# A change to a kernel

A Trainium2 kernel in raw Bass. Each change is traced through the code before it is run; then its result is given, and at the end why.

## The inputs

From the reference program:

~~~python
D_MODEL = 1024
BATCH = 1
SEQ = 512
DEPTH = 1
DEC_BATCH = 8
DEC_SEQ = 8
PAST_LEN = 256
PAGE_SIZE = 128
N_HEADS = 8
N_KV = 2
GROUP = N_HEADS // N_KV
HEAD_DIM = 64
ATTN_W = N_HEADS * HEAD_DIM
KV_W = N_KV * HEAD_DIM
CMP_LEN = 32
CMP_STRIDE = 16
SEL_LEN = 64
N_SEL = 8
WINDOW = 512
Q_BLOCK = 128
FORCE_BONUS = 1000.0
CONV_CH = D_MODEL // 2
CONV_WIDTH = 31
D_FF = 2816
FFN_CONV_WIDTH = 3
IN_W = ATTN_W + 6 * KV_W + 3 * N_HEADS + 2 * CONV_CH + 2 * D_MODEL
EPS = 1e-6
NEG = -1e30
TINY = 1e-30
kernel_name = "nsa_conformer_gated_hybrid_step"
~~~

The reference program's inputs, by name, type and shape:

~~~text
x_prompt: float32 [1, 512, 1024]
x_sample: float32 [8, 8, 1024]
cache_kv: float32 [1, 20, 128, 4, 2, 64]
state_kv_win: float32 [1, 8, 256, 2, 2, 64]
state_conv: float32 [1, 8, 30, 512]
state_ffn: float32 [1, 8, 2, 5632]
page_table: int32 [8, 2]
norm_mix_pre: float32 [1, 1024]
norm_mix_post: float32 [1, 1024]
norm_ffn_pre: float32 [1, 1024]
norm_ffn_post: float32 [1, 1024]
w_in: float32 [1, 1024, 4376]
w_phi_k: float32 [1, 2048, 64]
b_phi_k: float32 [1, 64]
w_phi_v: float32 [1, 2048, 64]
b_phi_v: float32 [1, 64]
w_attn_out: float32 [1, 512, 1024]
conv_w: float32 [1, 31, 512]
conv_b: float32 [1, 512]
conv_ln_g: float32 [1, 512]
conv_ln_b: float32 [1, 512]
w_conv_out: float32 [1, 512, 1024]
w_out: float32 [1, 1024, 1024]
w_up: float32 [1, 1024, 5632]
ffn_conv_w: float32 [1, 3, 5632]
ffn_conv_b: float32 [1, 5632]
w_down: float32 [1, 2816, 1024]
~~~

## The kernel

This version passes the check below. Parts that the changes do not touch are left out, as marked.

~~~python
from contextlib import ExitStack
import concourse.bass as bass
from concourse import mybir
F32 = mybir.dt.float32
F32R = mybir.dt.float32r
BF16 = mybir.dt.bfloat16
I32 = mybir.dt.int32
ALU = mybir.AluOpType
ACT = mybir.ActivationFunctionType
AX = mybir.AxisListType
P = 128
D = 1024
KT = D // P
SEQ = 512
DB, DT = 8, 8
NS = DB * DT
NT = SEQ + NS
TT = 5
HALF = NT // 2
PAST = 256
PAGE = 128
NPG = DB * PAST // PAGE
HEADS, KVH, G, HD = 8, 2, 4, 64
CL, CS = 32, 16
NCP = (SEQ - CL) // CS + 1
NCS = (PAST + DT - CL) // CS + 1
CC_T = SEQ + DB * PAST
NCALL = (CC_T - CL) // CS + 1
CH = 512
CT = CH // P
CW = 31
HIST = CW - 1
SB_S = HIST + DT
EXT = HIST + SEQ + DB * SB_S
FF = 2816
FT = FF // P
FW = 3
UEXT = 2 + SEQ + DB * (2 + DT)
CEXT = UEXT - 2
EPS = 1e-6
NEG = -1e30
TINY = 1e-30
OFF_KV = 512
OFF_GATE = OFF_KV + 6 * 128
OFF_GLU = OFF_GATE + 24
OFF_MRG = OFF_GLU + 2 * CH
IN_W = OFF_MRG + 2 * D
ROWS = [P] * 4 + [NS]
P_FW = 0
P_CW = P_FW + FW * 2 * FT
P_FB = P_CW + CW * CT
P_CB = P_FB + 2 * FT
P_GPRE = P_CB + CT
P_GFFN = P_GPRE + KT
P_LNG = P_GFFN + KT
P_LNB = P_LNG + CT
P_ALL = P_LNB + CT
S_GLU = 0
S_KV = S_GLU + 2 * CT
S_Q = S_KV + 6
S_GATE = S_Q + 4
S_G1 = S_GATE + 1
S_MRG = S_G1 + KT
S_OUT = S_MRG + 2 * KT
S_UP = S_OUT + KT
S_DOWN = S_UP + 2 * FT
S_END = S_DOWN + FT
MRG_DMAS = [1, 3]
KV_SLOT = (2, 3, 0, 4, 1, 5)
S_CMP_K = S_KV + 1
S_CST = S_KV + 4
S_TOK = S_Q
LN_MEAN, LN_XC, LN_SQ, LN_VAR, LN_TAKE = (49, 55), (50, 56), (51, 57), (61, 63), (62, 64)
SEQ_GROUPS = [(0, 3), (3, 3), (6, 2)]
AHEAD = 1
def slot_dmas(s):
    if S_Q <= s < S_GATE:
        return 2
    if S_MRG <= s < S_OUT:
        return MRG_DMAS[(s - S_MRG) % 2]
    if s == S_OUT + 1:
        return MRG_DMAS[1]
    return 1
def raw_value(s):
    return 16 * sum(slot_dmas(x) for x in range(s % 2, s + 1, 2))
UNITS = [(i, r, g, c) for i in (3, 2, 1, 0) for r in range(G) for c in (1, 2) for g in range(KVH)]
UNITS += [(4 + hf, 0, g, c) for hf in range(2) for c in (0, 1, 2) for g in range(KVH)]
NU = len(UNITS)
NPAIR = NU // 2
LAST = [max(n for n, u in enumerate(UNITS) if u[0] == q) for q in range(6)]
LN_ROOT, LN_NORM, LN_SWISH = NU, NU, NU + 4
FIRST = [min(n for n, u in enumerate(UNITS) if u[0] == q) for q in range(6)]
def place(q):
    return 3 - q if q < 4 else q
def width(n):
    q, _, _, c = UNITS[n]
    return (q + 1) * P if q < 4 else (DB * NCS if c == 0 else PAST + NS)
def build_layer(nc, x_prompt, x_sample, cache_kv, state_kv_win, state_conv, state_ffn, page_table,
# ... lines 99 to 104 left out
    with ctx:
        base = (nc.sbuf_base + 63) // 32 * 32
        def at(name, shape, dt, col):
            return nc.alloc_sbuf_tensor_at(name, shape, dt, offset=base + 4 * col)
        A = 0
        B = A + 2 * KT * NT
        C = B + 6 * 1024
        DD = C + 4 * NT
        E = DD + 6 * NT
        FV = E + TT * 768
        GK = FV + NPG * P
        H = GK + 2 * DB * PAST
        I = H + NPG * P
        J = I + 4096 + 2 * CC_T + 2 * 768
        K = J + CT * EXT + CT * NT + 8
# ... lines 120 to 132 left out
        gT = at("gT", [24, NT], F32, DD + 2 * NT)
# ... lines 134 to 136 left out
        phi = at("phi", [P, CL, P], F32, I)
        cc = at("cc", [P, 2, CS, CC_T // CS], F32, I + 4096)
        page = at("page", [P, 2, 768], F32, I + 4096 + 2 * CC_T)
        cst = at("cst", [P, 3, CH], F32, I + 4096 + 2 * CC_T)
# ... lines 141 to 152 left out
        ext = at("ext", [P, CT, EXT], F32, J)
        YC = J + CT * EXT + 8
# ... lines 155 to 186 left out
        def small(name, shape, dt=F32):
            cols = 1
            for d in shape[1:]:
                cols *= d
            if dt == BF16:
                cols = (cols + 1) // 2
            t = at(name, shape, dt, used[0])
            used[0] += (cols + 7) // 8 * 8
            return t
        ident = small("ident", [P, P])
# ... lines 197 to 230 left out
        ps = ctx.enter_context(nc.psum_tensor("ps", [P, 8, 512], F32))
        pf = ps[:, :, :].rearrange("p b n -> p (b n)")
        LO = 512 - HALF
        def pair(q, a=0, b=NT, m=P):
            return pf[0:m, 1024 * q + LO + a:1024 * q + LO + b]
        def sem(name):
            return ctx.enter_context(nc.semaphore(name))
# ... lines 238 to 240 left out
        slot_used = sem("slot_used")
# ... lines 242 to 245 left out
        bphi_in = sem("bphi_in")
        page_in = [sem("page_in0"), sem("page_in1")]
        phi_in = sem("phi_in")
        pool_init = sem("pool_init")
        const_ok = sem("const_ok")
        par_t = sem("par_t")
        par_ok = sem("par_ok")
# ... lines 253 to 267 left out
        past_ev = sem("past_ev")
# ... lines 269 to 280 left out
        gt_ok = sem("gt_ok")
# ... lines 282 to 284 left out
        ktok_t = sem("ktok_t")
        ktok_ok = sem("ktok_ok")
        cst_t = sem("cst_t")
        cst_ok = sem("cst_ok")
        cst_out = sem("cst_out")
        kv_out = sem("kv_out")
        win_out = sem("win_out")
        cmp_mm = sem("cmp_mm")
        cmp_ok = sem("cmp_ok")
# ... lines 294 to 395 left out
        def zps(i):
            q = 1024 * (i % 3)
            return pf[:, q:q + KT * ROWS[i]].rearrange("p (k t) -> p k t", t=ROWS[i])
        def mrg_step(b):
            return sum(MRG_DMAS[j % 2] for j in range(4) if (S_MRG + j) % 2 == b)
        def mrg_raw(j):
            return raw_value(S_MRG + j)
        def tap(c, l, part):
            w = par[:, P_CW + l * CT + c:P_CW + l * CT + c + 1]
            if part == 0:
                return w, ext[:, c, l:l + SEQ], yc[:, c, 0:SEQ]
            return (w, ext[:, c, HIST + SEQ:EXT].rearrange("p (b t) -> p b t", t=SB_S)[:, :, l:l + DT],
                    yc[:, c, SEQ:NT].rearrange("p (b t) -> p b t", t=DT))
        block = ctx.enter_context(nc.Block())
        @block.sync
        def _(sp):
            for i in range(4):
                sp.dma_start(x[:, i, :], x_prompt[0, i * P:(i + 1) * P, :]).then_inc(x_in[i], 16)
            sp.dma_start(x[0:NS, 4, :], xs_v).then_inc(x_in[4], 16)
            def ring_free(s):
                sp.wait_ge(hi_done, s - 1)
                sp.wait_ge(lo_done, s - 1)
            def col_tile(s, v, c0, n=P):
                if s >= 2:
                    ring_free(s)
                dst = rawk[:, s % 2] if n == P else raw[:, s % 2, 0:KT * n].rearrange("p (k n) -> p k n", n=n)
                sp.dma_start(dst, v[:, :, c0:c0 + n]).then_inc(raw_in[s % 2], 16)
            for c in range(CT):
                col_tile(S_GLU + 2 * c, w_in_v, OFF_GLU + CH + c * P)
# ... lines 425 to 432 left out
                    sp.dma_start(rawk[:, s % 2, :, g * HD:(g + 1) * HD], w_in_v[:, :, c0:c0 + HD])\
                      .then_inc(raw_in[s % 2], 16)
            col_tile(S_GATE, w_in_v, OFF_GATE, 24)
            for m in range(KT):
                col_tile(S_G1 + m, w_in_v, OFF_MRG + D + m * P)
            with sp.Fori(0, KT // 2) as i:
                for j in range(4):
                    b = (S_MRG + j) % 2
                    c1 = sp.snap((2 * i + j // 2 + 1) * P + (OFF_MRG if j % 2 == 0 else 0))
                    split = sp.snap(4 * i + (S_MRG + j - 1))
                    sp.wait_ge(lo_done, split)
                    if j % 2 == 0:
                        sp.dma_start(rawk[:, b], w_in_v[:, :, bass.ds(c1 - P, P)]).then_inc(raw_in[b], 16)
                    else:
                        for g in range(KVH):
                            sp.dma_start(rawk[g * HD:(g + 1) * HD, b, 0:G], w_ao_v[g, :, :, bass.ds(c1 - P, P)])\
                              .then_inc(raw_in[b], 16)
                        sp.dma_start(rawk[:, b, G:KT], w_co_v[:, :, bass.ds(c1 - P, P)]).then_inc(raw_in[b], 16)
            for half in range(2):
                for kc in range(KT // 2):
# ... lines 453 to 460 left out
            with sp.Fori(0, FT) as i:
                for j in range(2):
                    b = (S_UP + j) % 2
                    c1 = sp.snap((i + 1) * P + j * FF)
                    split = sp.snap(2 * i + (S_UP + j - 1))
                    sp.wait_ge(lo_done, split)
                    sp.dma_start(rawk[:, b], w_up_v[:, :, bass.ds(c1 - P, P)]).then_inc(raw_in[b], 16)
            for half in range(2):
                for kc in range(FT // 2):
# ... lines 470 to 473 left out
            for i in range(TT):
                sp.wait_ge(y_ok, i + 1)
                dst = y_prompt[0, i * P:(i + 1) * P, :] if i < 4 else ys_v
                sp.dma_start(dst, x1[0:ROWS[i], i, :]).then_inc(y_out, 16)
            sp.wait_ge(y_out, 16 * TT)
        @block.gpsimd
        def _(pool):
# ... lines 481 to 484 left out
            def fill(t, v):
                pool.wait_ge(pool_init, init[0])
                nc.gpsimd.memset(t, v).then_inc(pool_init, 1)
                init[0] += 1
            def select(t, op, fillv, b0, pattern, cm):
                pool.wait_ge(pool_init, init[0])
                nc.gpsimd.affine_select(out=t, in_=t, compare_op=op, fill=fillv, base=b0, pattern=pattern,
                                        channel_multiplier=cm).then_inc(pool_init, 1)
                init[0] += 1
            fill(ident[:, :], 0.0)
            select(ident[:, :], ALU.not_equal, 1.0, 0, [[-1, P]], 1)
            pool.wait_ge(pool_init, init[0])
            nc.gpsimd.tensor_copy(identb[:, :], ident[:, :]).then_inc(const_ok, 1)
            pool.wait_ge(ptab_in, 16)
            def load_page(n):
                if n >= 2:
                    pool.wait_ge(past_t, n - 1)
                    pool.wait_ge(vcopy, 2 * (n - 1))
                pg = pool.value_load(ptab[0:1, n:n + 1], min_val=0, max_val=cache_kv.shape[1] - 1)
                pool.dma_start(page[:, n % 2, 0:512], cache_v[bass.ds(pg, 1)].rearrange("a t n -> (a t) n"))\
                    .then_inc(page_in[n % 2], 16)
                pool.dma_start(page[:, n % 2, 512:768], swin_v[n]).then_inc(page_in[n % 2], 16)
            load_page(0)
            load_page(1)
# ... lines 509 to 532 left out
            nc.gpsimd.memset(mean_w[:, :], 1.0 / CH).then_inc(const_ok, 1)
            def load_phi(w):
                for g in range(KVH):
                    pool.dma_start(phi[g * HD:(g + 1) * HD, :, g * HD:(g + 1) * HD],
                                   w[0].rearrange("(l h) e -> h l e", h=HD)).then_inc(phi_in, 16)
            load_phi(w_phi_k)
            for g in range(KVH):
                for q, b in enumerate((b_phi_k, b_phi_v)):
                    pool.dma_start(bphi[g * HD:(g + 1) * HD, q:q + 1], b[0].unsqueeze(1)).then_inc(bphi_in, 16)
            for n in range(NPG):
                pool.wait_ge(page_in[n % 2], 32 * (n // 2 + 1))
                nc.gpsimd.tensor_copy(vsel[:, n, :], page[:, n % 2, 384:512]).then_inc(vcopy, 1)
                nc.gpsimd.tensor_copy(vwin[:, n, :], page[:, n % 2, 640:768]).then_inc(vcopy, 1)
                if n + 2 < NPG:
                    load_page(n + 2)
# ... lines 548 to 550 left out
                pool.wait_ge(kv_ok, j + 1)
                nc.gpsimd.tensor_copy(cc[:, j, :, 0:SEQ // CS],
                                      kvT[:, KV_SLOT[j], 0:SEQ].rearrange("p (a s) -> p s a", s=CS)).then_inc(cc_ok, 1)
            pool.wait_ge(cmp_mm, 1)
            load_phi(w_phi_v)
            for l in range(1, CW):
                pool.wait_ge(conv_prod, 2 * (l + 1))
                if l > 1:
# ... lines 559 to 574 left out
            for i in range(TT):
                src = x_prompt[0, i * P:(i + 1) * P, :] if i < 4 else xs_v
                pool.dma_start(x1[0:ROWS[i], i, :], src).then_inc(x1_in, 16)
            pool.wait_ge(slot_used, S_OUT)
            pool.wait_ge(kv_out, 16 * (4 * 2 + 1 + DB))
            pool.dma_start(sf[:, :], state_ffn[0].rearrange("b t f -> (b t) f")).then_inc(sf_in, 16)
# ... lines 581 to 598 left out
            pool.wait_ge(kv_out, 16 * (4 * 2 + 1 + DB))
            pool.wait_ge(cst_out, 16 * (1 + DB))
            pool.wait_ge(ffn_out, 32)
        @block.scalar
        def _(act):
# ... lines 604 to 615 left out
            def hi(s):
                act.wait_ge(raw_in[s % 2], raw_value(s))
                if s >= 2:
                    act.wait_ge(slot_used, s - 1)
                n = KT * 24 if s == S_GATE else 1024
                nc.scalar.copy(wh[:, s % 2, 0:n], raw[:, s % 2, 0:n]).then_inc(hi_done, 1)
            def z_high(i):
                m = ROWS[i]
                act.wait_ge(z_full, i + 1)
                nc.scalar.copy(zh[:, :, i * P:i * P + m], zps(i)).then_inc(zhi_ok, 1)
            act.wait_ge(rs_step, 1)
            nc.scalar.activation(ss[:, 0:1], ss[:, 0:1], ACT.Sqrt).then_inc(root_on, 1)
# ... lines 628 to 651 left out
            def cmp_bias(j):
                dst = (kcmp, vcmpT)[j]
                act.wait_ge(cmp_mm, j + 1)
                bk = 4
                nc.scalar.activation(dst[:, 0:NCP], ps[:, bk, 0:NCP], ACT.Identity, bias=bphi[:, j:j + 1])\
                    .then_inc(cmp_ok, 1)
                nc.scalar.activation(
                    dst[:, NCP:].rearrange("p (b n) -> p b n", n=NCS),
                    ps[:, bk, SEQ // CS:SEQ // CS + DB * PAST // CS].rearrange("p (b n) -> p b n", b=DB)[:, :, 0:NCS],
                    ACT.Identity, bias=bphi[:, j:j + 1]).then_inc(cmp_ok, 1)
            def state_rows_out():
                act.wait_ge(vcopy, 2 * NPG)
                act.wait_ge(cst_t, 1)
                nc.scalar.copy(cst[96:96 + HIST, 2, :], ps[0:HIST, 5, :]).then_inc(cst_ok, 1)
                for q, (_, nb) in enumerate(SEQ_GROUPS):
                    act.wait_ge(cst_t, q + 2)
                    nc.scalar.copy(cst[0:nb * SB_S, q, :], ps[0:nb * SB_S, (6, 7, 4)[q], :]).then_inc(cst_ok, 1)
                act.wait_ge(cst_ok, 4)
                act.dma_start(conv_prompt[0, 0], cst[96:96 + HIST, 2, :]).then_inc(cst_out, 16)
                for b in range(DB):
                    r0 = (b % 3) * SB_S + DT
                    act.dma_start(conv_sample[0, b], cst[r0:r0 + HIST, b // 3, :]).then_inc(cst_out, 16)
            def kv_rows(i):
                act.wait_ge(ktok_t, i + 1)
                b0 = (6 if i < 4 else 4) * 512
                nc.scalar.copy(ktok[0:ROWS[i], i, :], pf[0:ROWS[i], b0:b0 + 768]).then_inc(ktok_ok, 1)
            def kv_rows_out(i):
                act.wait_ge(ktok_ok, i + 1)
                act.dma_start(kvp_v[i * P:(i + 1) * P, :], ktok[:, i, 0:512]).then_inc(kv_out, 16)
                act.dma_start(winp_v[i * P:(i + 1) * P, :], ktok[:, i, 512:768]).then_inc(kv_out, 16)
            def conv_products(l0, l1):
                for l in range(l0, l1):
                    if l == 0:
                        act.wait_ge(hist_ok, 2 * CT)
                        act.wait_ge(glu_p, CT)
                        act.wait_ge(glu_ok, CT)
                    if l >= 4:
                        act.wait_ge(conv_3, l - 3)
                    for part in range(2):
                        w, src, dst = tap(CT - 1, l, part)
                        if l == 0:
                            nc.scalar.activation(dst, src, ACT.Identity, bias=par[:, P_CB + CT - 1:P_CB + CT],
                                                 scale=w).then_inc(conv_prod, 1)
                            continue
                        prod = cprod[:, l % 3, 0:SEQ] if part == 0 \
                            else cprod[:, l % 3, SEQ:NT].rearrange("p (b t) -> p b t", t=DT)
                        nc.scalar.activation(prod, src, ACT.Copy, scale=w).then_inc(conv_prod, 1)
            def cmp_exp(i):
                act.wait_ge(ce_in, i + 1)
                if i >= 1:
                    act.wait_ge(pc_ok, i)
                nc.scalar.activation(se[:, :, :], sc[:, :, :], ACT.Exp).then_inc(ce_ok, 1)
            for s in range(S_MRG):
                act.wait_ge(slot_used, s + 1)
                if s < S_MRG - 1:
                    hi(s + 2)
                e = s
                if s < S_KV:
                    if s % 2 == 0:
                        act.wait_ge(glu_p, s // 2)
                        act.wait_ge(glu_ok, s // 2)
                        nc.scalar.activation(sg[:, :], pair(e % 2), ACT.Sigmoid).then_inc(sg_ok, 1)
                elif s < S_Q:
                    nc.scalar.copy(kvT[:, KV_SLOT[s - S_KV], :], pair(e % 2)).then_inc(kv_ok, 1)
                elif s < S_GATE:
                    nc.scalar.mul(qT[:, s - S_Q, :], pair(e % 2), HD ** -0.5).then_inc(q_ok, 1)
                elif s == S_GATE:
                    nc.scalar.activation(gT[:, :], pair(e % 2, m=24), ACT.Sigmoid).then_inc(gt_ok, 1)
                else:
                    nc.scalar.activation(g1[:, s - S_G1, :], pair(e % 2), ACT.Sigmoid).then_inc(g1_ok, 1)
                if s == S_Q + 2:
                    cmp_bias(1)
                if s == S_CMP_K + 1:
                    act.wait_ge(bphi_in, 64)
                    cmp_bias(0)
                if S_CMP_K < s < S_MRG:
                    n = S_MRG - 1 - S_CMP_K
                    conv_products(CW * (s - S_CMP_K - 1) // n, CW * (s - S_CMP_K) // n)
                if s == S_CST:
                    state_rows_out()
                if s >= S_TOK and s < S_GATE:
                    kv_rows(s - S_TOK)
                    if s > S_TOK:
                        kv_rows_out(s - S_TOK - 1)
                if s == S_GATE - 1:
                    kv_rows(TT - 1)
                    kv_rows_out(TT - 2)
            act.wait_ge(q_ok, G)
            nc.scalar.copy(qs[:, :, :].rearrange("p h (b r t) -> p (h b) r t", r=G, t=DT),
                           qT[:, :, SEQ:NT].rearrange("p r (b t) -> p b r t", t=DT)).then_inc(qs_ok, 1)
            act.wait_ge(mid_t, 1)
            nc.scalar.copy(gtok[:, 0:4, :], ps[:, 5, 0:96].rearrange("p (i c) -> p i c", c=24)).then_inc(gtok_ok, 1)
            nc.scalar.copy(gtok[0:NS, 4, :], ps[0:NS, 5, 96:120]).then_inc(gtok_ok, 1)
            act.wait_ge(cst_out, 16 * (1 + DB))
            cmp_exp(0)
            act.wait_ge(conv_3, CW - 1)
            for n in range(NU + 7):
# ... lines 749 to 755 left out
                if 0 <= m < NU and m % 2:
# ... lines 757 to 760 left out
                    if q < 4:
                        nc.scalar.copy(pT_at[m % 4][:, 0:width(m)], ps[:, 4 + m % 2, 0:width(m)]).then_inc(pt_odd, 1)
                    elif c == 0:
                        nc.scalar.copy(pT_at[m % 4][0:DB * NCS, 0:P], ps[0:DB * NCS, 4 + m % 2, 0:P])\
                            .then_inc(pt_odd, 1)
                    else:
                        nc.scalar.copy(pT_at[m % 4][:, 0:PAST], ps[:, 4 + m % 2, 0:PAST]).then_inc(pt_half, 1)
                        nc.scalar.copy(pT_at[m % 4][0:NS, PAST:PAST + P], ps[0:NS, 4 + m % 2, PAST:PAST + P])\
                            .then_inc(pt_odd, 1)
                if n == 2:
                    act.wait_ge(vc_t, 1)
                    nc.scalar.copy(vcp[:, :], ps[0:NCP, 6, 256:256 + P]).then_inc(vc_ok, 1)
                    nc.scalar.copy(vcs[:, :], ps[0:DB * NCS, 6, 384:384 + P]).then_inc(vc_ok, 1)
                if n == 4:
                    hi(S_MRG + 1)
                if n == 5:
                    act.wait_ge(ktok_ok, TT)
                    act.dma_start(kvs_v, ktok[0:NS, TT - 1, 0:512]).then_inc(kv_out, 16)
                if 6 <= n < 6 + DB:
# ... lines 780 to 823 left out
            def square(i, half, s_end, junk_i, done):
                if half == 1 and i < TT - 1:
                    act.wait_ge(o_tile if s_end == S_UP else d_tile, i + 1)
                else:
                    act.wait_ge(slot_used, s_end)
                m = ROWS[i]
                nc.scalar.activation(junk_i[0:m], ps[0:m, (half * TT + i) % 8, :], ACT.Square,
                                     accum_out=ssh[0:m, half, i:i + 1]).then_inc(done, 1)
# ... lines 832 to 874 left out
            for kc in range(FT // 2):
                hi(S_DOWN + kc + 2)
                for q in range(2 * kc, min(2 * kc + 2, 11)):
                    act.wait_ge(ul_t, q + 1)
                    nc.scalar.copy(ustage[:, q * 512:(q + 1) * 512], ps[0:18, 5 + q % 3, :]).then_inc(ul_ev, 1)
            act.wait_ge(ffn_out, 32)
            act.wait_ge(gp2_in, 16)
            def root4(i):
                act.wait_ge(rs4_step, 2 * i + 2)
                m = ROWS[i]
                nc.scalar.activation(rstd[0:m, i:i + 1], ss[0:m, i:i + 1], ACT.Sqrt).then_inc(rs4, 1)
# ... lines 886 to 897 left out
        def _(dve):
            def lo(s):
                dve.wait_ge(hi_done, s + 1)
                n = KT * 24 if s == S_GATE else 1024
                nc.vector.tensor_tensor(wl[:, s % 2, 0:n], raw[:, s % 2, 0:n], wh[:, s % 2, 0:n].bitcast(F32),
                                        ALU.subtract).then_inc(lo_done, 1)
# ... lines 904 to 906 left out
            nc.vector.memset(ss[:, :], 0.0).then_inc(rs_step, 1)
            nc.vector.memset(ext[:, :, 0:HIST], 0.0).then_inc(ext0, 1)
            def z_low(i):
                m = ROWS[i]
                dve.wait_ge(zhi_ok, i + 1)
                nc.vector.tensor_tensor(zl[:, :, i * P:i * P + m], zps(i), zh[:, :, i * P:i * P + m].bitcast(F32),
                                        ALU.subtract).then_inc(z_ok, 1)
# ... lines 914 to 938 left out
            for hf in range(2):
                dve.wait_ge(scv_t, hf + 1)
                for c in range(CT):
                    b0 = HIST + SEQ + 4 * hf * SB_S
                    nc.vector.tensor_copy(
                        ext[:, c, b0:b0 + 4 * SB_S].rearrange("p (b t) -> p b t", t=SB_S)[:, :, 0:HIST],
                        ps[:, 4 + hf, c * 120:(c + 1) * 120].rearrange("p (b t) -> p b t", t=HIST)).then_inc(hist_ok, 1)
            def past(n):
                dve.wait_ge(past_t, n + 1)
                bk = 4 + n % 4
                a0 = (SEQ + n * P) // CS
                for j in range(2):
                    nc.vector.tensor_copy(cc[:, j, :, a0:a0 + P // CS],
                                          ps[:, bk, j * P:(j + 1) * P].rearrange("p (a s) -> p s a", s=CS))\
                        .then_inc(past_ev, 1)
                nc.vector.tensor_copy(kpast[:, :, n * P:(n + 1) * P],
                                      ps[:, bk, 256:512].rearrange("p (j t) -> p j t", j=2)).then_inc(past_ev, 1)
            def conv_taps(done, tiles, l0, l1):
                for l in range(l0, l1):
                    for part in range(2):
                        for n, c in enumerate(tiles):
                            w, src, dst = tap(c, l, part)
                            if l == 0:
                                if part == 0 and n == 0:
                                    dve.wait_ge(hist_ok, 2 * CT)
                                    dve.wait_ge(ext0, 1)
                                    dve.wait_ge(glu_p, tiles[-1] + 1)
                                    dve.wait_ge(glu_ok, tiles[-1] + 1)
                                nc.vector.tensor_scalar(dst, src, w, par[:, P_CB + c:P_CB + c + 1], ALU.mult,
                                                        ALU.add).then_inc(done, 1)
                            else:
                                dve.wait_ge(done, (2 * (l - 1) + part) * len(tiles) + n + 1)
                                nc.vector.scalar_tensor_tensor(dst, src, w, dst, ALU.mult, ALU.add)\
                                    .then_inc(done, 1)
            cstep = [0]
            def link(ins):
                cstep[0] += 1
                ins.then_inc(cs_step, 1)
                dve.wait_ge(cs_step, cstep[0])
            def cmp_soft(i):
                dve.wait_ge(cs_full, i + 1)
                link(nc.vector.tensor_tensor(
                    sc[:, :, :], ps[:, 7, 0:HEADS * 32].rearrange("p (h n) -> p h n", n=32)[:, :, 0:NCP],
                    cneg[:, 3 - i, :].unsqueeze(1).broadcast_to([P, HEADS, NCP]), ALU.add))
                link(nc.vector.tensor_reduce(cmax[:, :], sc[:, :, :], AX.X, ALU.max))
                nc.vector.tensor_tensor(sc[:, :, :], sc[:, :, :],
                                        cmax[:, :].unsqueeze(2).broadcast_to([P, HEADS, NCP]),
                                        ALU.subtract).then_inc(ce_in, 1)
# ... lines 987 to 999 left out
            def cmp_turn(i, hf):
                dve.wait_ge(pct_full, 2 * i + hf + 1)
                if i >= 2:
                    dve.wait_ge(pv_done, LAST[3 - (i - 2)] + 1)
                nc.vector.tensor_copy(pcT[:, i % 2, 4 * hf:4 * hf + 4, :].rearrange("p h t -> p (h t)"),
                                      ps[0:NCP, 7, :]).then_inc(pct_ok, 1)
            for s in range(S_MRG):
                if s < S_MRG - 1:
                    lo(s + 2)
                e = s
                if s < S_KV:
                    past(2 * s)
                    past(2 * s + 1)
                    if s % 2:
                        c = s // 2
                        dve.wait_ge(sg_ok, c + 1)
                        dve.wait_ge(slot_used, s + 1)
                        nc.vector.tensor_tensor(ext[:, c, HIST:HIST + SEQ], sg[:, 0:SEQ], pair(e % 2, 0, SEQ),
                                                ALU.mult).then_inc(glu_p, 1)
# ... lines 1019 to 1024 left out
                    s0 = S_GLU + 2 * (tiles[-1] + 1)
                    if s0 <= s < S_MRG:
                        conv_taps(done, tiles, CW * (s - s0) // (S_MRG - s0), CW * (s + 1 - s0) // (S_MRG - s0))
                if s == S_GATE:
                    dve.wait_ge(cst_out, 16 * (1 + DB))
                    cmp_soft(0)
            dve.wait_ge(gtok_ok, 2)
# ... lines 1032 to 1145 left out
            def gained(i, half, sq, out, gain, done):
                dve.wait_ge(sq, half * TT + i + 1)
                m = ROWS[i]
                cols = slice(half * 512, (half + 1) * 512)
                nc.vector.tensor_tensor(out[0:m, i, cols], ps[0:m, (half * TT + i) % 8, :], gain[0:m, cols],
                                        ALU.mult).then_inc(done, 1)
            def first_half(sq, pre):
                dve.wait_ge(sq, TT)
                nc.vector.tensor_scalar(ssh[:, 0, 0:4], ssh[:, 0, 0:4], 1.0 / D, EPS, ALU.mult, ALU.add)\
                    .then_inc(pre, 1)
                nc.vector.tensor_scalar(ssh[0:NS, 0, 4:5], ssh[0:NS, 0, 4:5], 1.0 / D, EPS, ALU.mult, ALU.add)\
                    .then_inc(pre, 1)
            def mean_square(i, sq, pre, step):
                m = ROWS[i]
                dve.wait_ge(sq, TT + i + 1)
                dve.wait_ge(pre, 2)
                nc.vector.scalar_tensor_tensor(ss[0:m, i:i + 1], ssh[0:m, 1, i:i + 1], 1.0 / D, ssh[0:m, 0, i:i + 1],
                                               ALU.mult, ALU.add).then_inc(step, 1)
                dve.wait_ge(step, 2 * i + 1)
                nc.vector.reciprocal(ss[0:m, i:i + 1], ss[0:m, i:i + 1]).then_inc(step, 1)
            def add_normed(i, src, rs, ev, ok):
                m = ROWS[i]
                dve.wait_ge(rs, i + 1)
                dve.wait_ge(ev, TT + i + 1)
                nc.vector.scalar_tensor_tensor(x1[0:m, i, :], src[0:m, i, :], rstd[0:m, i:i + 1], x1[0:m, i, :],
                                               ALU.mult, ALU.add).then_inc(ok, 1)
# ... lines 1172 to 1258 left out
        def _(pe):
            def three(out, a, b, start, stop):
                (ah, al), (bh, bl) = a, b
                nc.tensor.matmul(out, ah, bh, start=start, stop=False)
                nc.tensor.matmul(out, ah, bl, start=False, stop=False)
                return nc.tensor.matmul(out, al, bh, start=False, stop=stop)
            def tile(q, slot, k0, kn, src, m=P, view=None, halves=(0, 1)):
                for h in halves:
                    cols = slice(h * HALF, (h + 1) * HALF)
                    for k in range(kn):
                        if view is None:
                            w = (whk[:, slot, k0 + k, :], wlk[:, slot, k0 + k, :])
                        else:
                            w = (view[0][:, k, :], view[1][:, k, :])
                        last = three(pair(q, h * HALF, (h + 1) * HALF, m), w,
                                     (src[0][:, k, cols], src[1][:, k, cols]), k == 0, k == kn - 1)
                return last
# ... lines 1276 to 1281 left out
            def turn_x(src, full, taken):
                for k in range(KT):
                    if k >= 4:
                        pe.wait_ge(taken, k - 3)
                    for i in range(TT):
                        c0 = 1024 * (k % 4) + i * P
                        mm = nc.tensor.transpose(pf[:, c0:c0 + ROWS[i]], src[0:ROWS[i], i, k * P:(k + 1) * P],
                                                 ident[0:ROWS[i], 0:ROWS[i]])
                    mm.then_inc(full, 1)
                pe.wait_ge(taken, KT)
# ... lines 1292 to 1302 left out
            m = P_ALL - 2 * P
            nc.tensor.transpose(ps[:, 6, 2 * P:P_ALL], par_raw[0:m, 2, :], ident[0:m, 0:m]).then_inc(par_t, 1)
            pe.wait_ge(z_ok, 3)
            pe.wait_ge(scv_in, 32)
# ... lines 1307 to 1311 left out
            def past(n):
                pe.wait_ge(page_in[n % 2], 32 * (n // 2 + 1))
                if n == 0:
                    pe.wait_ge(hist_ok, 2 * CT)
                    pe.wait_ge(par_ok, 2)
                if n >= 4:
                    pe.wait_ge(past_ev, 3 * (n - 3))
                for j, c0 in enumerate((0, 128, 256, 512)):
                    mm = nc.tensor.transpose(ps[:, 4 + n % 4, j * P:(j + 1) * P], page[:, n % 2, c0:c0 + P],
                                             ident[:, :])
                mm.then_inc(past_t, 1)
            def compress(j, t0=0, t1=CL):
                if t0 == 0:
                    pe.wait_ge(phi_in, 32 * (j + 1))
                    pe.wait_ge(cc_ok, j + 1)
                    pe.wait_ge(past_ev, 3 * NPG)
                    if j == 1:
                        pe.wait_ge(cst_ok, 4)
                for t in range(t0, t1):
                    mm = nc.tensor.matmul(ps[:, 4, 0:NCALL], phi[:, t, :],
                                          cc[:, j, t % CS, t // CS:t // CS + NCALL],
                                          start=(t == 0), stop=(t == CL - 1))
                if t1 == CL:
                    mm.then_inc(cmp_mm, 1)
            def state_rows():
                for c in range(CT):
                    mm = nc.tensor.transpose(ps[0:HIST, 5, c * P:(c + 1) * P], ext[:, c, SEQ:SEQ + HIST], ident[:, :])
                mm.then_inc(cst_t, 1)
                for q, (b0, nb) in enumerate(SEQ_GROUPS):
                    if q == 2:
                        pe.wait_ge(cmp_ok, 2)
                    for c in range(CT):
                        c0 = HIST + SEQ + b0 * SB_S
                        mm = nc.tensor.transpose(ps[0:nb * SB_S, (6, 7, 4)[q], c * P:(c + 1) * P],
                                                 ext[:, c, c0:c0 + nb * SB_S], ident[:, :])
                    mm.then_inc(cst_t, 1)
            def kv_rows(i):
                if i == 0:
                    pe.wait_ge(kv_ok, 6)
                    pe.wait_ge(cst_ok, 4)
                elif i < 4:
                    pe.wait_ge(ktok_ok, i)
                else:
                    pe.wait_ge(cmp_ok, 4)
                for j in range(6):
                    c0 = (6 if i < 4 else 4) * 512 + j * P
                    mm = nc.tensor.transpose(pf[0:ROWS[i], c0:c0 + P], kvT[:, KV_SLOT[j], i * P:i * P + ROWS[i]], ident[:, :])
                mm.then_inc(ktok_t, 1)
            def cmp_scores(i):
                q0 = (3 - i) * P
                if i == 0:
                    pe.wait_ge(q_ok, G)
                    pe.wait_ge(ktok_ok, TT - 1)
                else:
                    pe.wait_ge(pct_ok, 2 * i)
                for h in range(HEADS):
                    g, r = h // G, h % G
                    if h == G:
                        pe.wait_ge(cs_half, i + 1)
                    mm = nc.tensor.matmul(ps[:, 7, h * 32:h * 32 + NCP], qT[g * HD:(g + 1) * HD, r, q0:q0 + P],
                                          kcmp[g * HD:(g + 1) * HD, 0:NCP], start=True, stop=True)
                    if h == G - 1:
                        mm.then_inc(cs_half, 1)
                mm.then_inc(cs_full, 1)
            z = (zh, zl)
            for s in range(S_MRG):
                pe.wait_ge(lo_done, s + 1)
                if s >= 2:
# ... lines 1380 to 1385 left out
                    elif t < S_Q:
                        pe.wait_ge(kv_ok, t - S_KV + 1)
                    elif t < S_GATE:
                        pe.wait_ge(q_ok, t - S_Q + 1)
                    elif t == S_GATE:
                        pe.wait_ge(gt_ok, 1)
                    else:
                        pe.wait_ge(g1_ok, t - S_G1 + 1)
                if s == S_GATE:
                    vh = wh[:, s % 2, 0:KT * 24].rearrange("p (k n) -> p k n", n=24)
                    vl = wl[:, s % 2, 0:KT * 24].rearrange("p (k n) -> p k n", n=24)
                    tile(s % 2, s % 2, 0, KT, z, 24, (vh, vl), (0,))
                    cmp_scores(0)
                    tile(s % 2, s % 2, 0, KT, z, 24, (vh, vl), (1,)).then_inc(slot_used, 1)
                elif s == 0:
                    pe.wait_ge(z_ok, 4)
                    tile(0, 0, 0, KT, z, halves=(0,))
                    pe.wait_ge(z_ok, TT)
                    tile(0, 0, 0, KT, z, halves=(1,)).then_inc(slot_used, 1)
                else:
                    tile(s % 2, s % 2, 0, KT, z).then_inc(slot_used, 1)
                if s < S_KV:
                    past(2 * s)
                    past(2 * s + 1)
                if s == S_CMP_K:
                    compress(0)
                if s == S_CST:
                    state_rows()
                if s >= S_TOK and s < S_GATE:
                    kv_rows(s - S_TOK)
                if s == S_Q + 1:
                    compress(1)
                if s == S_GATE - 1:
                    kv_rows(TT - 1)
            def cmp_turn(i, hf):
                if hf == 0:
                    pe.wait_ge(pc_ok, i + 1)
                else:
                    pe.wait_ge(pct_ok, 2 * i + 1)
                for h in range(4):
                    mm = nc.tensor.transpose(ps[0:NCP, 7, h * P:(h + 1) * P], sm[:, 4 * hf + h, :], ident[:, :])
                mm.then_inc(pct_full, 1)
# ... lines 1428 to 1634 left out
            def last_rows(half, kc):
                if half or kc > 5:
                    return
                pe.wait_ge(u_kept, 4 * FT)
                for q in range(2 * kc, min(2 * kc + 2, 11)):
                    if q >= 3:
                        pe.wait_ge(ul_ev, q - 2)
                    for t in range(4):
                        mm = nc.tensor.transpose(ps[0:18, 5 + q % 3, t * P:(t + 1) * P], ulast[:, 4 * q + t, :],
                                                 ident[:, :])
                    mm.then_inc(ul_t, 1)
# ... lines 1646 to 1648 left out
_INS = ["x_prompt", "x_sample", "cache_kv", "state_kv_win", "state_conv", "state_ffn", "page_table",
# ... lines 1650 to 1652 left out
_OUTS = [(1, SEQ, D), (DB, DT, D), (1, 1, SEQ, 4, KVH, HD), (1, DB, DT, 4, KVH, HD), (1, 1, SEQ, 2, KVH, HD),
         (1, DB, PAST + DT, 2, KVH, HD), (1, 1, HIST, CH), (1, DB, HIST, CH), (1, 1, FW - 1, 2 * FF),
         (1, DB, FW - 1, 2 * FF)]
def kernel(**inputs):
# ... lines 1657 to 1662 left out
    for name in _INS:
        a = _np.ascontiguousarray(inputs[name])
        arrays[f"in_{name}_dram"] = a
        args.append(nc.dram_tensor(f"in_{name}_dram", a.shape, _mybir.dt.from_np(a.dtype), kind="ExternalInput").ap())
    for i, shape in enumerate(_OUTS):
        args.append(nc.dram_tensor(f"out_{i}_dram", shape, _mybir.dt.float32, kind="ExternalOutput").ap())
# ... lines 1669 to 1672 left out
~~~

## The check

Each version is built for the chip and then run in the instruction-level simulator with its race detector on. The run must end, and the outputs must be finite and agree with the reference within bounds. A version can fail by a data race, a semaphore race, a deadlock, NaN or inf, wrong values, a read of memory that it has not written, or a refusal by the build. The simulator fills memory that was never written with NaN and refuses most reads of bytes that still belong to an earlier tile. The race detector takes semaphore waits and drains, with what follows from them, as order. Queue order serves between TensorE's matmuls and transposes, except in the row-tile case below; on another engine it does not order a compute instruction's write after an earlier compute instruction's read, whatever the distance. It also counts as data races, when nothing orders them, two engines on one PSUM bank and 32-partition quadrant, reads included; two matmuls from different row tiles of one tiling mode into one bank and quadrant; and two Pool instructions in which different Q7 cores both read or both write the same 16 partitions, the cores being counted from each operand's start partition. A wait on an engine's compute instruction covers its earlier compute instructions. Most reads of SBUF or PSUM bytes last written under another tensor's name are refused, padding included.

## Change 1, to the kernel above

~~~diff
--- before.py
+++ after.py
@@ -67,8 +67,9 @@
 S_END = S_DOWN + FT
 MRG_DMAS = [1, 3]
 KV_SLOT = (2, 3, 0, 4, 1, 5)
-S_CMP_K = S_KV + 1
-S_CST = S_KV + 4
+S_CMP_K = 2 * KT
+S_CMP_V = S_GATE
+S_CST = 2 * KT
 S_TOK = S_Q
 LN_MEAN, LN_XC, LN_SQ, LN_VAR, LN_TAKE = (49, 55), (50, 56), (51, 57), (61, 63), (62, 64)
 SEQ_GROUPS = [(0, 3), (3, 3), (6, 2)]
@@ -246,6 +247,7 @@
         bphi_in = sem("bphi_in")
         page_in = [sem("page_in0"), sem("page_in1")]
         phi_in = sem("phi_in")
+        phi_v_in = sem("phi_v_in")
         pool_init = sem("pool_init")
         const_ok = sem("const_ok")
         par_t = sem("par_t")
@@ -433,6 +435,10 @@
                     sp.dma_start(rawk[:, s % 2, :, g * HD:(g + 1) * HD], w_in_v[:, :, c0:c0 + HD])\
                       .then_inc(raw_in[s % 2], 16)
             col_tile(S_GATE, w_in_v, OFF_GATE, 24)
+            sp.wait_ge(cmp_mm, 1)
+            for g in range(KVH):
+                sp.dma_start(phi[g * HD:(g + 1) * HD, :, g * HD:(g + 1) * HD],
+                             w_phi_v[0].rearrange("(l h) e -> h l e", h=HD)).then_inc(phi_v_in, 16)
             for m in range(KT):
                 col_tile(S_G1 + m, w_in_v, OFF_MRG + D + m * P)
             with sp.Fori(0, KT // 2) as i:
@@ -551,8 +557,6 @@
                 pool.wait_ge(kv_ok, j + 1)
                 nc.gpsimd.tensor_copy(cc[:, j, :, 0:SEQ // CS],
                                       kvT[:, KV_SLOT[j], 0:SEQ].rearrange("p (a s) -> p s a", s=CS)).then_inc(cc_ok, 1)
-            pool.wait_ge(cmp_mm, 1)
-            load_phi(w_phi_v)
             for l in range(1, CW):
                 pool.wait_ge(conv_prod, 2 * (l + 1))
                 if l > 1:
@@ -659,21 +663,23 @@
                     dst[:, NCP:].rearrange("p (b n) -> p b n", n=NCS),
                     ps[:, bk, SEQ // CS:SEQ // CS + DB * PAST // CS].rearrange("p (b n) -> p b n", b=DB)[:, :, 0:NCS],
                     ACT.Identity, bias=bphi[:, j:j + 1]).then_inc(cmp_ok, 1)
-            def state_rows_out():
+            def state_rows_out(q):
                 act.wait_ge(vcopy, 2 * NPG)
-                act.wait_ge(cst_t, 1)
-                nc.scalar.copy(cst[96:96 + HIST, 2, :], ps[0:HIST, 5, :]).then_inc(cst_ok, 1)
-                for q, (_, nb) in enumerate(SEQ_GROUPS):
-                    act.wait_ge(cst_t, q + 2)
-                    nc.scalar.copy(cst[0:nb * SB_S, q, :], ps[0:nb * SB_S, (6, 7, 4)[q], :]).then_inc(cst_ok, 1)
-                act.wait_ge(cst_ok, 4)
-                act.dma_start(conv_prompt[0, 0], cst[96:96 + HIST, 2, :]).then_inc(cst_out, 16)
-                for b in range(DB):
-                    r0 = (b % 3) * SB_S + DT
-                    act.dma_start(conv_sample[0, b], cst[r0:r0 + HIST, b // 3, :]).then_inc(cst_out, 16)
+                act.wait_ge(cst_t, q + 1)
+                if q == 0:
+                    nc.scalar.copy(cst[96:96 + HIST, 2, :], ps[0:HIST, 5, :]).then_inc(cst_ok, 1)
+                    return
+                n = SEQ_GROUPS[q - 1][1] * SB_S
+                nc.scalar.copy(cst[0:n, q - 1, :], ps[0:n, 5, :]).then_inc(cst_ok, 1)
+                if q == 3:
+                    act.wait_ge(cst_ok, 4)
+                    act.dma_start(conv_prompt[0, 0], cst[96:96 + HIST, 2, :]).then_inc(cst_out, 16)
+                    for b in range(DB):
+                        r0 = (b % 3) * SB_S + DT
+                        act.dma_start(conv_sample[0, b], cst[r0:r0 + HIST, b // 3, :]).then_inc(cst_out, 16)
             def kv_rows(i):
                 act.wait_ge(ktok_t, i + 1)
-                b0 = (6 if i < 4 else 4) * 512
+                b0 = 6 * 512
                 nc.scalar.copy(ktok[0:ROWS[i], i, :], pf[0:ROWS[i], b0:b0 + 768]).then_inc(ktok_ok, 1)
             def kv_rows_out(i):
                 act.wait_ge(ktok_ok, i + 1)
@@ -719,7 +725,7 @@
                     nc.scalar.activation(gT[:, :], pair(e % 2, m=24), ACT.Sigmoid).then_inc(gt_ok, 1)
                 else:
                     nc.scalar.activation(g1[:, s - S_G1, :], pair(e % 2), ACT.Sigmoid).then_inc(g1_ok, 1)
-                if s == S_Q + 2:
+                if s == S_CMP_V + 1:
                     cmp_bias(1)
                 if s == S_CMP_K + 1:
                     act.wait_ge(bphi_in, 64)
@@ -727,15 +733,12 @@
                 if S_CMP_K < s < S_MRG:
                     n = S_MRG - 1 - S_CMP_K
                     conv_products(CW * (s - S_CMP_K - 1) // n, CW * (s - S_CMP_K) // n)
-                if s == S_CST:
-                    state_rows_out()
-                if s >= S_TOK and s < S_GATE:
+                if S_CST <= s < S_CST + 4:
+                    state_rows_out(s - S_CST)
+                if S_TOK <= s < S_TOK + TT:
                     kv_rows(s - S_TOK)
                     if s > S_TOK:
                         kv_rows_out(s - S_TOK - 1)
-                if s == S_GATE - 1:
-                    kv_rows(TT - 1)
-                    kv_rows_out(TT - 2)
             act.wait_ge(q_ok, G)
             nc.scalar.copy(qs[:, :, :].rearrange("p h (b r t) -> p (h b) r t", r=G, t=DT),
                            qT[:, :, SEQ:NT].rearrange("p r (b t) -> p b r t", t=DT)).then_inc(qs_ok, 1)
@@ -945,7 +948,7 @@
                         ps[:, 4 + hf, c * 120:(c + 1) * 120].rearrange("p (b t) -> p b t", t=HIST)).then_inc(hist_ok, 1)
             def past(n):
                 dve.wait_ge(past_t, n + 1)
-                bk = 4 + n % 4
+                bk = 4 + n % 2
                 a0 = (SEQ + n * P) // CS
                 for j in range(2):
                     nc.vector.tensor_copy(cc[:, j, :, a0:a0 + P // CS],
@@ -1007,9 +1010,9 @@
                 if s < S_MRG - 1:
                     lo(s + 2)
                 e = s
+                if s < NPG:
+                    past(s)
                 if s < S_KV:
-                    past(2 * s)
-                    past(2 * s + 1)
                     if s % 2:
                         c = s // 2
                         dve.wait_ge(sg_ok, c + 1)
@@ -1025,7 +1028,7 @@
                     s0 = S_GLU + 2 * (tiles[-1] + 1)
                     if s0 <= s < S_MRG:
                         conv_taps(done, tiles, CW * (s - s0) // (S_MRG - s0), CW * (s + 1 - s0) // (S_MRG - s0))
-                if s == S_GATE:
+                if s == S_G1 + 3:
                     dve.wait_ge(cst_out, 16 * (1 + DB))
                     cmp_soft(0)
             dve.wait_ge(gtok_ok, 2)
@@ -1314,54 +1317,51 @@
                 if n == 0:
                     pe.wait_ge(hist_ok, 2 * CT)
                     pe.wait_ge(par_ok, 2)
-                if n >= 4:
-                    pe.wait_ge(past_ev, 3 * (n - 3))
+                if n >= 2:
+                    pe.wait_ge(past_ev, 3 * (n - 1))
                 for j, c0 in enumerate((0, 128, 256, 512)):
-                    mm = nc.tensor.transpose(ps[:, 4 + n % 4, j * P:(j + 1) * P], page[:, n % 2, c0:c0 + P],
+                    mm = nc.tensor.transpose(ps[:, 4 + n % 2, j * P:(j + 1) * P], page[:, n % 2, c0:c0 + P],
                                              ident[:, :])
                 mm.then_inc(past_t, 1)
             def compress(j, t0=0, t1=CL):
                 if t0 == 0:
-                    pe.wait_ge(phi_in, 32 * (j + 1))
+                    pe.wait_ge((phi_in, phi_v_in)[j], 32)
                     pe.wait_ge(cc_ok, j + 1)
                     pe.wait_ge(past_ev, 3 * NPG)
                     if j == 1:
-                        pe.wait_ge(cst_ok, 4)
+                        pe.wait_ge(cmp_ok, 2)
                 for t in range(t0, t1):
                     mm = nc.tensor.matmul(ps[:, 4, 0:NCALL], phi[:, t, :],
                                           cc[:, j, t % CS, t // CS:t // CS + NCALL],
                                           start=(t == 0), stop=(t == CL - 1))
                 if t1 == CL:
                     mm.then_inc(cmp_mm, 1)
-            def state_rows():
+            def state_rows(q):
+                if q == 0:
+                    pe.wait_ge(past_ev, 3 * NPG)
+                    n, c0 = HIST, SEQ
+                else:
+                    pe.wait_ge(cst_ok, q)
+                    b0, nb = SEQ_GROUPS[q - 1]
+                    n, c0 = nb * SB_S, HIST + SEQ + b0 * SB_S
                 for c in range(CT):
-                    mm = nc.tensor.transpose(ps[0:HIST, 5, c * P:(c + 1) * P], ext[:, c, SEQ:SEQ + HIST], ident[:, :])
+                    mm = nc.tensor.transpose(ps[0:n, 5, c * P:(c + 1) * P], ext[:, c, c0:c0 + n], ident[:, :])
                 mm.then_inc(cst_t, 1)
-                for q, (b0, nb) in enumerate(SEQ_GROUPS):
-                    if q == 2:
-                        pe.wait_ge(cmp_ok, 2)
-                    for c in range(CT):
-                        c0 = HIST + SEQ + b0 * SB_S
-                        mm = nc.tensor.transpose(ps[0:nb * SB_S, (6, 7, 4)[q], c * P:(c + 1) * P],
-                                                 ext[:, c, c0:c0 + nb * SB_S], ident[:, :])
-                    mm.then_inc(cst_t, 1)
             def kv_rows(i):
                 if i == 0:
                     pe.wait_ge(kv_ok, 6)
-                    pe.wait_ge(cst_ok, 4)
-                elif i < 4:
+                else:
                     pe.wait_ge(ktok_ok, i)
-                else:
-                    pe.wait_ge(cmp_ok, 4)
                 for j in range(6):
-                    c0 = (6 if i < 4 else 4) * 512 + j * P
+                    c0 = 6 * 512 + j * P
                     mm = nc.tensor.transpose(pf[0:ROWS[i], c0:c0 + P], kvT[:, KV_SLOT[j], i * P:i * P + ROWS[i]], ident[:, :])
                 mm.then_inc(ktok_t, 1)
             def cmp_scores(i):
                 q0 = (3 - i) * P
                 if i == 0:
                     pe.wait_ge(q_ok, G)
-                    pe.wait_ge(ktok_ok, TT - 1)
+                    pe.wait_ge(ktok_ok, TT)
+                    pe.wait_ge(cmp_ok, 2)
                 else:
                     pe.wait_ge(pct_ok, 2 * i)
                 for h in range(HEADS):
@@ -1394,9 +1394,7 @@
                 if s == S_GATE:
                     vh = wh[:, s % 2, 0:KT * 24].rearrange("p (k n) -> p k n", n=24)
                     vl = wl[:, s % 2, 0:KT * 24].rearrange("p (k n) -> p k n", n=24)
-                    tile(s % 2, s % 2, 0, KT, z, 24, (vh, vl), (0,))
-                    cmp_scores(0)
-                    tile(s % 2, s % 2, 0, KT, z, 24, (vh, vl), (1,)).then_inc(slot_used, 1)
+                    tile(s % 2, s % 2, 0, KT, z, 24, (vh, vl)).then_inc(slot_used, 1)
                 elif s == 0:
                     pe.wait_ge(z_ok, 4)
                     tile(0, 0, 0, KT, z, halves=(0,))
@@ -1404,19 +1402,18 @@
                     tile(0, 0, 0, KT, z, halves=(1,)).then_inc(slot_used, 1)
                 else:
                     tile(s % 2, s % 2, 0, KT, z).then_inc(slot_used, 1)
-                if s < S_KV:
-                    past(2 * s)
-                    past(2 * s + 1)
+                if s < NPG:
+                    past(s)
                 if s == S_CMP_K:
                     compress(0)
-                if s == S_CST:
-                    state_rows()
-                if s >= S_TOK and s < S_GATE:
+                if S_CST <= s < S_CST + 4:
+                    state_rows(s - S_CST)
+                if S_TOK <= s < S_TOK + TT:
                     kv_rows(s - S_TOK)
-                if s == S_Q + 1:
+                if s == S_CMP_V:
                     compress(1)
-                if s == S_GATE - 1:
-                    kv_rows(TT - 1)
+                if s == S_G1 + 2:
+                    cmp_scores(0)
             def cmp_turn(i, hf):
                 if hf == 0:
                     pe.wait_ge(pc_ok, i + 1)
~~~

### Trace

Step 1. The diff, hunk by hunk.
- Constants: S_CMP_K goes from 9 to 16, S_CMP_V = 18 is new, S_CST goes from 12 to 16, and S_TOK stays 14. The others are S_KV 8, S_Q 14, S_GATE 18, S_G1 19, S_MRG 27.
- A new semaphore `phi_v_in`. SP waits `cmp_mm` 1 and loads w_phi_v into `phi` between slots 18 and 19. Pool loses that wait and load.
- Act: `state_rows_out(q)` is split over s = 16..19 and reads bank 5 only. `kv_rows` always reads banks 6 and 7, at s = 14..18. `cmp_bias(1)` runs at s = 19 and `cmp_bias(0)` at 17. `conv_products` starts at 17.
- DVE: `past` uses banks 4 and 5, one per s for s < 16. `cmp_soft(0)` moves to s = 22.
- PE: `past(s)` runs one per s, `compress(0)` at 16 and `compress(1)` at 18 (bank 4). `state_rows(0..3)` run at 16..19 in bank 5, `kv_rows(0..4)` at 14..18 in banks 6 and 7, and `cmp_scores(0)` at 21 in bank 7. The gate tile is no longer split.

Step 2. `past`, banks 4 and 5. past(0) waits `hist_ok` 8, so the history in banks 4 and 5 has been copied out. past(2) waits `past_ev` 3, meaning all three copies of past(0) are done. past(15) waits 42 = 3*14, which is past(13), the last owner of bank 5. DVE uses `bk = 4 + n % 2`, the same banks. Page loading needs only `past_t` n-1 and `vcopy` 2(n-1); page 15 needs `past_t` 14, reached at s = 13. Every one of these waits is met by earlier work.

Step 3. Can SP's new wait deadlock? SP waits `cmp_mm` 1 after slot 18 is issued. That DMA needs `hi_done` and `lo_done` 17, both available. PE at s = 16 does tile(16), then compress(0), which waits `phi_in` 32 (two Pool DMAs), `cc_ok` 1 and `past_ev` 48. `cc_ok` comes from Pool after 16 pages and `kv_ok` 1. `past_ev` 48 comes from DVE at s = 15, after lo(17), whose slot is loaded already. None of these needs slot 19. DVE stalls in lo(19) at s = 17, and resumes once SP continues and Act runs hi(19). No cycle.

Step 4. `phi` overwrite. The k weights landed (`phi_in` 32) before compress(0). Its last matmul raises `cmp_mm`, and SP writes after that. compress(1) waits `phi_v_in` 32, the full count of both DMAs. `phi_in` no longer goes above 32. The bytes have the same name, and the off-diagonal blocks are not touched by either load.

Step 5. Bank 4. past(14) is drained by `past_ev` 48. compress(1) waits `cmp_ok` 2, both copies of cmp_bias(0), made by Act at s = 17. At Act s = 19, cmp_bias(1) waits `cmp_mm` 2, from PE s = 18. Nothing on PE between them needs that result.

Step 6. Bank 5. state_rows(0) waits `past_ev` 48, and state_rows(q) waits `cst_ok` q, made by Act at s = 15+q. For q = 3, PE at 19 waits for Act at 18. Act at 18 needs `slot_used` 19, `cst_t` 3 and slot 20. All precede PE's wait. After s = 19, tile(22) waits for g1_ok of s = 20 under `t = s-2`, and Act issues the bank 5 and bank 4 copies of s = 19 before it. Act is strict FIFO, and a wait on a later compute instruction covers the earlier compute instructions, so the lost `cst_ok` 4 wait leaves no hole for the later users of banks 4 and 5.

Step 7. `cst` over the page bytes: `cst` starts at I + 4096 + 2*CC_T like `page`. Act waits `vcopy` 32 and `cst_t` 1, which follows past(15). That closes it. cmp_soft(0) still waits all nine DMAs of `cst_out`, issued at Act s = 19.

Step 8. Banks 6 and 7. kv_rows(0) at s = 14 follows `par_ok` 2 of past(0). kv_rows(i) waits `ktok_ok` i. kv_rows(4) fits at s = 18 with `ktok_ok` 4 from Act s = 17. cmp_scores(0) waits `ktok_ok` 5 before writing bank 7, and `cmp_ok` 2 before reading `kcmp`.

Step 9. Does the moved kv_rows(4) still read live kvT bytes? `gT = at("gT", [24, NT], F32, DD + 2 * NT)`. The map reserves `E = DD + 6 * NT` for one region 6*NT columns wide. kvT is indexed by six slots of NT columns. Its own `at` line is left out, but the other regions match other tensors: A takes 16*NT for zh/zl, B 6*1024 for raw/wh/wl, C 4*NT for qT, E TT*768 for ktok. kvT at DD is the reading that fits, and the order `KV_SLOT = (2, 3, 0, 4, 1, 5)` puts the compressed K, of no use once copied out, into slot 2, columns DD+2*NT to DD+3*NT. That is exactly gT's place.

Step 10. Order under that placement. In the old code kv_rows(4) ran at PE s = 17, before tile(18). Act writes gT at s = 18 after `act.wait_ge(slot_used, 19)`, raised by tile(18), so the old reads were covered. In the new code PE at s = 18 issues tile(18) with `slot_used` 19, then state_rows(2), then kv_rows(4). For j = 0 it transposes `kvT[:, 2, 512:576]` on 128 partitions. Act in its s = 18 pass waits `slot_used` 19, runs hi(20), then writes `gT[:, :]`, partitions 0..23 and columns 0..575 of those same bytes. Columns 512..575 are both read and written.

Step 11. Is there another edge? hi(20) waits only `raw_in` and `slot_used` 19. Act waits `cst_t` 3 and `ktok_t` 5 only after the sigmoid, in state_rows_out(2) and kv_rows(4). On the PE side, kv_rows(4) waits `ktok_ok` 4 and state_rows(2) waits `cst_ok` 2, both from Act's s = 17 pass; neither waits `gt_ok`. Read and write are therefore unordered both ways. If the write came first, the transpose would also read bytes under gT's name.

Step 12. Neighbouring aliases: g1 is first written after `slot_used` 20, which covers kv_rows(4). cprod and yc start no earlier than before on Act. `sc` follows `cs_full`, after compress(1) in PE order.

Step 13. The waits on banks, phi and cst hold, and no deadlock appears. The fault is gT written over kvT slot 2 while kv_rows(4), moved past the gate tile, still has to read it. It is unordered on every schedule, so the detector is expected to report a data race. A refused read under another name is possible if Act comes first, though hi(20) delays Act. The remaining doubt is kvT's unprinted address.

Verdict before the run: it fails with a data race (chance of passing: 12 in 100).

### Result

The version failed with a data race.

~~~text
RaceCondition: Single-core race (core 0)
READ(kvT_57) without proper synchronization with prior op WRITE(gT_62) which is Activation instruction #84, but this READ is only synchronized with Activation instructions through #80.
Prior Instruction I-1331 : ACT Activation out=[dt.float32@gT_62_set:[[576, 24], [1, 576]]] in=[dt.float32@ps_set+224:[[4096, 24], [1, 576]], 0, 1, 0] func=ActivationFunctionType.Sigmoid  update:S[gt_ok]++1
Current Instruction I-5022 :  PE Matmult wait:S[ktok_ok]>=4 out=[dt.float32@ps_set+3072:[[4096, 64], [1, 128]]] in=[dt.float32@ident_111_set:[[128, 128], [1, 128]], dt.float32@kvT_57_set+1664:[[3456, 128], [1, 64]]] start_tensor_calc=True stop_tensor_calc=True is_transpose=True tile_size=(128, 64) tile_position=(0, 0) 
~~~

## Trying a fix

Steps 9 to 11 found this. READ(kvT_57) at offset 1664 = 2*576+512 is kv_rows(4) behind ktok_ok 4; WRITE(gT_62) is Act's gate sigmoid. The repair needs the write to wait for those reads: `ktok_t` 5 before it keeps the new PE placement.

~~~diff
--- before.py
+++ after.py
@@ -723,4 +723,5 @@
                     nc.scalar.mul(qT[:, s - S_Q, :], pair(e % 2), HD ** -0.5).then_inc(q_ok, 1)
                 elif s == S_GATE:
+                    act.wait_ge(ktok_t, TT)
                     nc.scalar.activation(gT[:, :], pair(e % 2, m=24), ACT.Sigmoid).then_inc(gt_ok, 1)
                 else:
~~~

The last `ktok_t` increment follows all transposes of kv_rows(4), so gT is written after every kvT read there. The new risk is a cycle, but PE reaches that increment on `cst_ok` 2 and `ktok_ok` 4, both from Act's pass at s = 17, and `gt_ok` is first awaited at s = 20. What remains is an alias in left-out lines that the stopped run hid, or a fault in the moved bank uses. Chance of passing: 85 in 100.

The patched version passed the check.

The run confirms that the wait orders the gate sigmoid after the last kvT transposes and closes no cycle; it shows nothing of a chip, where the patched version was not run. The patch cures the fault. It gives up the overlap of the sigmoid with `kv_rows(4)`, though that Act pass waited for `ktok_t` 5 further down anyway. PE could instead issue `kv_rows(4)` before tile(18), so that `slot_used` 19 covers it.

## Why change 1 failed

The rule that decides the case is the checker's: semaphore waits, with what follows from them, order two engines. The Trainium skill's architecture overview says the same of the chip: engines run in parallel and only semaphores order them. Before the change, `kv_rows(TT - 1)` ran at s = 17, ahead of tile(18), so the `slot_used` wait covered it. A chip could put gate values into the compressed-K rows of the sample output, on 24 channels (not run).

The trace in hindsight. The verdict was right, and steps 9 to 11 decided it. Step 9 placed kvT by inference, because its `at` line is left out; the message supports it with row 3456 = 6*576, an offset inside slot 2 and the named gT write. Step 13 left open which access comes first: the message lists the gT write as the prior operation, and the checker reported the race rather than a refused read. The patched version, which adds only one wait before the sigmoid, supports the closures of steps 2 to 8 in the simulator.

To carry over. When a read is moved past the instruction whose semaphore another engine waits on, list every tensor placed on the same bytes and check that its next writer is still ordered after the moved read, by a wait of its own or by what follows from other waits, since the old wait no longer covers it.
